# A change to a kernel

A Trainium2 kernel in Tile. Each change is traced through the code before it is run; then its result is given, and at the end why.

## The inputs

From the reference program:

~~~python
D_MODEL = 1024
BATCH = 1
SEQ = 512
DEPTH = 2
CHUNK = 64
Q_BLOCK = 128
N_HEADS = 4
HEAD_DIM = 128
BRANCH_W = N_HEADS * HEAD_DIM
RET_DK = HEAD_DIM
RET_DV = HEAD_DIM
GLA_DK = HEAD_DIM // 2
GLA_DV = HEAD_DIM
GLA_LOWRANK = 16
GLA_TAU = 16.0
FOX_D = HEAD_DIM
N_BRANCH = 3
D_FF = 2816
CONV_W = 3
ROPE_BASE = 10000.0
EPS = 1e-6
IN_SPLITS = (
    N_HEADS * RET_DK, N_HEADS * RET_DK, N_HEADS * RET_DV, N_HEADS * RET_DV,
    N_HEADS * GLA_DK, N_HEADS * GLA_DK, N_HEADS * GLA_DV, GLA_LOWRANK, N_HEADS * GLA_DV,
    N_HEADS * FOX_D, N_HEADS * FOX_D, N_HEADS * FOX_D, N_HEADS,
)
IN_W = sum(IN_SPLITS)
kernel_name = 'hybrid_ret_gla_fox_adaln_convffn'
F32 = jnp.float32
_drawn_inputs = setup_inputs
def setup_inputs(seed: int = 0) -> dict:
    key = jax.random.key(seed)
    ks = jax.random.split(key, 24)
    def nrm(k, shape, scale):
        return jax.random.normal(k, shape, F32) * scale
    L, D = DEPTH, D_MODEL
    return {
        'x': nrm(ks[0], (BATCH, SEQ, D), 1.0),
        'c': nrm(ks[1], (BATCH, D), 1.0),
        'norm1_g': 1.0 + nrm(ks[2], (L, D), 0.02),
        'norm2_g': 1.0 + nrm(ks[3], (L, D), 0.02),
        'w_ada': nrm(ks[4], (L, D, 6 * D), 0.5 * D ** -0.5),
        'b_ada': nrm(ks[5], (L, 6 * D), 0.02),
        'w_in': nrm(ks[6], (L, D, IN_W), D ** -0.5),
        'w_gla_a2': nrm(ks[7], (L, GLA_LOWRANK, N_HEADS * GLA_DK), GLA_LOWRANK ** -0.5),
        'b_gla_a': nrm(ks[8], (L, N_HEADS * GLA_DK), 0.1),
        'b_fox_f': 1.0 + nrm(ks[9], (L, N_HEADS), 0.1),
        'ret_norm_g': 1.0 + nrm(ks[10], (L, N_HEADS * RET_DV), 0.02),
        'gla_norm_g': 1.0 + nrm(ks[11], (L, GLA_DV), 0.02),
        'q_norm_g': 1.0 + nrm(ks[12], (L, FOX_D), 0.02),
        'k_norm_g': 1.0 + nrm(ks[13], (L, FOX_D), 0.02),
        'w_br': nrm(ks[14], (L, N_BRANCH, BRANCH_W, D), BRANCH_W ** -0.5),
        'w_mg': nrm(ks[15], (L, D, N_BRANCH * D), D ** -0.5),
        'b_mg': nrm(ks[16], (L, N_BRANCH * D), 0.02),
        'w_o': nrm(ks[17], (L, D, D), D ** -0.5),
        'w_up': nrm(ks[18], (L, D, 2 * D_FF), D ** -0.5),
        'w_conv': nrm(ks[19], (L, CONV_W, D_FF), CONV_W ** -0.5),
        'b_conv': nrm(ks[20], (L, D_FF), 0.02),
        'w_down': nrm(ks[21], (L, D_FF, D), D_FF ** -0.5),
    }
def setup_inputs(seed=0):
    import zlib
    import numpy as np
    out = dict(_drawn_inputs(seed))
    spreads = {}
    factors = {'norm1_g': 5.813,
     'norm2_g': 6.748,
     'b_gla_a': 7.698,
     'b_fox_f': 8.0,
     'ret_norm_g': 8.0,
     'gla_norm_g': 8.0,
     'q_norm_g': 8.0,
     'k_norm_g': 8.0,
     'b_mg': 8.0,
     'b_conv': 8.0}
    for name, (base, spread) in spreads.items():
        noise = np.random.default_rng([zlib.crc32(name.encode()), seed]).standard_normal(out[name].shape)
        drawn = base * np.exp(spread * noise) if base else spread * noise
        out[name] = jnp.asarray(drawn.astype(out[name].dtype))
    for name, factor in factors.items():
        out[name] = (out[name] * factor).astype(out[name].dtype)
    return out
~~~

## The kernel

This version passes the check below. Parts that the changes do not touch are left out, as marked.

~~~python
from contextlib import ExitStack
import concourse.bass as bass
import concourse.tile as tile
from concourse import mybir
from concourse._compat import with_exitstack
F32 = mybir.dt.float32
F32R = mybir.dt.float32r
BF16 = mybir.dt.bfloat16
AF = mybir.ActivationFunctionType
ALU = mybir.AluOpType
AX = mybir.AxisListType
E_ = ("e", 0)
P0 = ("p", 0)
P1 = ("p", 1)
P2 = ("p", 2)
L = 2
W0, W1, W2 = 10, 5, 10
K0, K1 = 2, 5
GB0 = 8
S0, S1, S2, S3 = 5, 2, 10, 8
NA = 3
D = 1024
S = 512
NH = 4
HD = 128
DFF = 2816
KD = D // 128
KFF = DFF // 128
NB = S // 128
EPS = 1e-6
GKW = 276
UW = 1024
PC = {}
# ... lines 34 to 37 left out
    _o += _w
NP = _o
CC = {}
_o = 0
for _n, _w in (("ident", 128), ("suf", 128), ("mask", 128), ("ind", 2),
               ("eps", 1), ("heps", 1), ("one", 1), ("mhalf", 1)):
    CC[_n] = (_o, _w)
    _o += _w
NC = _o
H0 = slice(0, S // 2)
H1 = slice(S // 2, S)
def _plan():
    v, w = [], [0]
    def plain(n):
        for _ in range(n):
            v.append(("r", w[0], None))
            w[0] += 1
    def pair():
        b = w[0]
        a11, a21, a12, a22 = ((b + 2 * i, b + 2 * i + 1) for i in range(4))
        for dst, src in ((a11, None), (a21, a22), (a12, None), (a21, a11), (a11, a21), (a21, a12), (a22, None)):
            for i in range(2):
                v.append(("r", dst[i], None if src is None else src[i]))
        w[0] += 8
    for _ in range(L):
        plain(8 + 3 + 2)
        pair()
        pair()
        plain(12 + 36 + 8 + 6 + 2 * (KFF - 3) + KFF)
    lim, m = [0], 0
    for t in v:
        m = max(m, t[1] + 1)
        lim.append(m)
    return v, lim
@with_exitstack
def tile_hybrid_layers(ctx: ExitStack, tc: tile.TileContext, xT, cvec, wall, wada, par, a2, cst, tabs, out):
    nc = tc.nc
    PS = bass.MemoryType.PSUM
    const = ctx.enter_context(tc.tile_pool(name="const", bufs=1))
    slots = ctx.enter_context(tc.tile_pool(name="slots", bufs=NSLOT))
    wr_p = ctx.enter_context(tc.tile_pool(name="wr", bufs=6))
    wh_p = ctx.enter_context(tc.tile_pool(name="wh", bufs=5))
    wl_p = ctx.enter_context(tc.tile_pool(name="wl", bufs=5))
    sm_p = ctx.enter_context(tc.tile_pool(name="sm", bufs=2))
    dr_p = ctx.enter_context(tc.tile_pool(name="dr", bufs=2, space=bass.MemoryType.DRAM))
    psm = ctx.enter_context(tc.tile_pool(name="psm", bufs=8 - NA, space=PS))
    psa = ctx.enter_context(tc.tile_pool(name="psa", bufs=NA, space=PS))
    V, A, G, T, Q = nc.vector, nc.scalar, nc.gpsimd, nc.tensor, nc.sync
    def slot(nm, dt=F32):
        return slots.tile([128, S], dt, tag="slot", name=nm)
    def bm(nm="bm"):
        return psm.tile([128, S], F32, tag="m", name=nm)
    live = [0]
    def free(n=1):
        live[0] -= n
    def ba(nm="ba"):
        live[0] += 1
        return psa.tile([128, S], F32, tag="a", name=nm)
    C = const.tile([128, NC], F32, tag="cst", name="cst")
    def cc(n):
        o, w = CC[n]
        return C[:, o:o + w]
    P_l = [const.tile([128, NP], F32, tag=f"par{l}", name=f"par{l}") for l in range(L)]
    def pp(l, n, i=0, w=1):
        o, _ = PC[n]
        return P_l[l][:, o + i:o + i + w]
    mod = [const.tile([128, 48], F32, tag=f"mod{l}", name=f"mod{l}") for l in range(L)]
    der = [const.tile([128, 32], F32, tag=f"der{l}", name=f"der{l}") for l in range(L)]
    a2t = [const.tile([21, 256], F32, tag=f"a2{l}", name=f"a2{l}") for l in range(L)]
    cact = const.tile([128, D], F32, tag="cact", name="cact")
    ones = const.tile([128, 128], F32, tag="ones", name="ones")
    onesr = const.tile([128, 128], F32R, tag="onesr", name="onesr")
    warm = const.tile([128, S], BF16, tag="warm", name="warm")
# ... lines 111 to 114 left out
    NU = len(plan)
    def dbg(*a):
        if DBG:
            print(*a, tickcount[0], "unit", cur[0])
    endv, accs, last = {}, [], {}
    for i, t in enumerate(plan):
        if t[2] is not None:
            accs.append((i, t[1], t[2], last.get(t[1], -1)))
        endv[t[1]] = last[t[1]] = i
    def dma_to(u, soft=False):
        while state["dma"] < wlim[min(u, NU)]:
            i = state["dma"]
            if soft and sum(endv[k] >= state["lo"] for k in range(i)) >= 6:
                return
            raw[i] = wr_p.tile([128, UW], F32, tag="wr", name="wr")
            Q.dma_start(out=raw[i], in_=wall[i])
            state["dma"] += 1
    def acc_to(u):
        while accs and accs[0][0] < u and accs[0][3] < state["lo"] and accs[0][1] in raw:
            _, dst, src, _ = accs.pop(0)
            G.dma_start(out=raw[dst], in_=wall[src], accum_op=ALU.add)
    def prep_hi(u):
        while state["prep"] < min(u, NU):
            i = state["prep"]
            dma_to(i + 1)
            acc_to(i + 1)
            hi = wh_p.tile([128, UW], F32R, tag="wh", name="wh")
            A.copy(hi, raw[plan[i][1]])
            wgt[i] = (hi, None)
            state["prep"] += 1
    def prep_lo(u):
        while state["lo"] < min(u, NU):
            i = state["lo"]
            hi = wgt[i][0]
            lo = wl_p.tile([128, UW], F32R, tag="wl", name="wl")
            V.tensor_tensor(lo, raw[plan[i][1]], hi.bitcast(F32), op=ALU.subtract)
            wgt[i] = (hi, lo)
            state["lo"] += 1
            acc_to(i + 6)
    def prep_to(u):
        prep_hi(u)
        prep_lo(u)
# ... lines 157 to 159 left out
    def ada_dma():
        if ada_jobs and not ada_raw:
            l, b, post = ada_jobs.pop(0)
            r = wr_p.tile([128, D], F32, tag="wr", name="ar")
            Q.dma_start(out=r, in_=wada[l * 48 + b])
            ada_raw.append((l, b, post, r))
    def ada_sum(l, b, r):
        V.scalar_tensor_tensor(out=r, in0=r, scalar=1.0, in1=cact, op0=ALU.mult, op1=ALU.mult,
                               accum_out=mod[l][:, b:b + 1])
    def ada_step():
        if ada_raw:
            l, b, post, r = ada_raw.pop(0)
            ada_sum(l, b, r)
            if post:
                post()
        ada_dma()
    def ada_need(l, sec):
        while any(j[:2] <= (l, sec * 8 + 7) for j in ada_raw + ada_jobs):
            ada_step()
    def ada_fin(l, sec, k0, k1):
        m = mod[l][:, sec * 8 + k0:sec * 8 + k1]
        b = pp(l, "bada", sec * 8 + k0, k1 - k0)
        if sec in (1, 4):
            V.scalar_tensor_tensor(out=m, in0=m, scalar=1.0, in1=b, op0=ALU.add, op1=ALU.add)
            V.tensor_tensor(m, m, pp(l, "g1" if sec == 1 else "g2", k0, k1 - k0), op=ALU.mult)
        else:
            V.tensor_tensor(m, m, b, op=ALU.add)
    for l in range(L):
        for sec in ((0, 1, 2, 3, 4, 5) if l else (2, 3, 4, 5)):
            for b in range(8):
                ada_jobs.append((l, sec * 8 + b, (lambda l=l, sec=sec: ada_fin(l, sec, 0, 8)) if b == 7 else None))
    def setup_layer(l):
        Q.dma_start(out=P_l[l], in_=par[l])
        Q.dma_start(out=a2t[l], in_=a2[l])
    def derive(l):
        d = der[l]
        V.tensor_scalar(d[:, 0:24], pp(l, "bmg", 0, 24), 0.5, None, op0=ALU.mult)
        V.tensor_scalar(d[:, 24:28], pp(l, "retg", 0, 4), 0.5, None, op0=ALU.mult)
        V.tensor_scalar(d[:, 28:29], pp(l, "glag"), 0.5, None, op0=ALU.mult)
        V.tensor_scalar(d[:, 29:30], pp(l, "qg"), float(HD) ** -0.5, None, op0=ALU.mult)
    pend = []
    active = []
    queue = []
    def flush():
        while pend:
            pend.pop(0)()
    def advance(kind):
        for g in list(active):
# ... lines 208 to 216 left out
            if g[1] is None:
                active.remove(g)
    def tick(n=1, fl=True):
        for g in active:
            g[2] = False
        if cool[0] > 0:
            cool[0] -= 1
        if queue and len(active) < 8 and cool[0] == 0:
            it, cool[0] = queue.pop(0)
            active.append([it, next(it), False])
        advance("e")
        if fl:
            flush()
        advance("p")
        if ada_on[0] and tickcount[0] % 2 == 1:
            ada_step()
        tickcount[0] += 1
        if DBG:
            print("T", tickcount[0], len(active), len(queue), live[0], cur[0], [g[0].__name__ for g in active])
    tickcount = [0]
    cool = [0]
    ada_on = [True]
    def drain():
        flush()
        while active or queue:
            tick(1)
    def mm3(o, wh, wl, ah, al, first, last):
        T.matmul(o, lhsT=wh, rhs=ah, start=first, stop=False)
        T.matmul(o, lhsT=wh, rhs=al, start=False, stop=False)
        T.matmul(o, lhsT=wl, rhs=ah, start=False, stop=last)
    cur = [0]
    depth = [3]
    far = [1]
    def ahead():
        prep_to(cur[0] + depth[0])
        dma_to(cur[0] + depth[0] + far[0], far[0] > 1)
    def unit():
        u = cur[0]
        prep_to(u + 1)
        cur[0] += 1
        return wgt.pop(u)
    def col_block(act, evac, half=True, ticks=1):
        ahead()
        wh, wl = unit()
        o = bm()
        for kc in range(KD):
            sl = slice(kc * 128, kc * 128 + 128)
            mm3(o, wh[:, sl], wl[:, sl], act[kc][0], act[kc][1], kc == 0, kc == KD - 1)
            if kc == 3:
                tick(ticks)
        pend.append(lambda: evac(o))
        tick(ticks, False)
    HS = (slice(0, S // 2), slice(S // 2, S))
    FULL = slice(0, S)
    def square_acc(k, acc, ts=FULL):
        if k == 0:
            A.activation(acc[:, ts], x[k][:, ts], AF.Square)
        else:
            t = slot("sq")
            A.activation(t[:, ts], x[k][:, ts], AF.Square)
            V.tensor_tensor(acc[:, ts], acc[:, ts], t[:, ts], op=ALU.add)
    class Norm:
        def __init__(self, acc):
            self.acc = acc
            self.ps = bm("nrm")
            self.pb = bm("nrmb")
            self.rb = slot("rb")
            self.v = sm_p.tile([128, 4], F32, tag="v", name="v")
            self.r = sm_p.tile([128, 4], F32, tag="r", name="r")
        def sums(self, b0, b1):
            for b in range(b0, b1):
                T.matmul(self.ps[:, b:b + 1], lhsT=self.acc[:, b * 128:b * 128 + 128], rhs=ones[:, 0:1],
                         start=True, stop=True)
            v, r = self.v[:, b0:b1], self.r[:, b0:b1]
            V.tensor_scalar(v, self.ps[:, b0:b1], 1.0 / D, EPS, op0=ALU.mult, op1=ALU.add)
            G.tensor_tensor(r, v, cc("mhalf").to_broadcast([128, b1 - b0]), op=ALU.pow)
        def spread(self, b0, b1, copy=True):
            for b in range(b0, b1):
                T.matmul(self.pb[:, b * 128:b * 128 + 128], lhsT=self.r[:, b:b + 1].to_broadcast([128, 128]),
                         rhs=cc("ident"), start=True, stop=True)
            if copy:
                self.copy(b0, b1)
        def copy(self, b0, b1):
            ts = slice(b0 * 128, b1 * 128)
            A.copy(self.rb[:, ts], self.pb[:, ts])
    def h_alloc():
        return [(slot("hhi", F32R), slot("hlo", F32R)) for _ in range(KD)]
    tks = {}
    xs = {}
    def h_a(l, sec, k, rb, h, ts):
        Acol = mod[l][:, (sec + 1) * 8 + k:(sec + 1) * 8 + k + 1]
        Bcol = mod[l][:, sec * 8 + k:sec * 8 + k + 1]
        t = tks.get((l, k)) if sec == 0 else None
        if t is None:
            t = slot("ht")
        if sec == 0:
            tks[l, k] = t
        V.scalar_tensor_tensor(out=t[:, ts], in0=x[k][:, ts], scalar=Acol, in1=rb[:, ts], op0=ALU.mult, op1=ALU.mult)
        A.activation(h[k][0][:, ts], t[:, ts], AF.Identity, bias=Bcol)
        return t
    def h_b(l, sec, k, t, h, ts):
        Bcol = mod[l][:, sec * 8 + k:sec * 8 + k + 1]
        V.scalar_tensor_tensor(out=h[k][1][:, ts], in0=t[:, ts], scalar=Bcol, in1=h[k][0][:, ts].bitcast(F32),
                               op0=ALU.add, op1=ALU.subtract)
    def ada0_load(k):
        for i in (1, 0):
            for q in range(2):
                ada0[k, i, q] = slot("ad")
                Q.dma_start(out=ada0[k, i, q], in_=wada[i * 8 + k, :, q * S:q * S + S])
    def ada0_part(kc, i):
        part = sm_p.tile([128, 2], F32, tag="part", bufs=4, name="part")
        for q in range(2):
            r = ada0[kc, i, q]
            V.scalar_tensor_tensor(out=r, in0=r, scalar=1.0, in1=cact[:, q * S:q * S + S], op0=ALU.mult,
                                   op1=ALU.mult, accum_out=part[:, q:q + 1])
        return part
    def ada0_fin(kc, i, part, E):
        m = mod[0][:, i * 8 + kc:i * 8 + kc + 1]
        E.tensor_tensor(m, part[:, 0:1], part[:, 1:2], op=ALU.add)
        E.tensor_tensor(m, m, pp(0, "bada", i * 8 + kc), op=ALU.add)
        if i:
            E.tensor_scalar(m, m, 1.0, None, op0=ALU.add)
            E.tensor_tensor(m, m, pp(0, "g1", kc), op=ALU.mult)
    def ada0_sum(kc, i, E=G):
        ada0_fin(kc, i, ada0_part(kc, i), E)
    def head_group(l, sec, nm, h, half):
        live[0] += NA
        GB = GB0 if not half else 6
        depth[0] = 1
        banks = [psa.tile([128, S], F32, tag="a", name="ga") for _ in range(NA)] + [bm() for _ in range(GB - NA)]
        got = {}
        def mms(kc, hf, bs=range(GB)):
            ts = FULL if hf is None else HS[hf]
            fl = [kc * GB + b for b in bs]
            for f in fl:
                if f // 8 not in got:
                    got[f // 8] = unit()
            for n, (wi, hi) in enumerate(((0, 0), (1, 0), (0, 1))):
                for f in fl:
                    T.matmul(banks[f % GB][:, ts], lhsT=got[f // 8][wi][:, (f % 8) * 128:(f % 8) * 128 + 128],
                                 rhs=h[kc][hi][:, ts], start=kc == 0 and hf != 1 and n == 0,
                                 stop=kc == KD - 1 and n == 2, skip_group_check=hf is not None)
# ... lines 359 to 387 left out
            def hc(n=1):
                for _ in range(n):
                    if hq:
                        kc, hf = hq.pop(0)
                        hp.append((kc, hf, h_a(l, sec, kc, nm.rb, h, HS[hf])))
                    if hp and (len(hp) > 1 or not hq):
                        kc, hf, t = hp.pop(0)
                        h_b(l, sec, kc, t, h, HS[hf])
# ... lines 396 to 415 left out
    def tail_blocks(js, n, wof, act, upd, sq, acc, nxt):
# ... lines 417 to 424 left out
                    def f(hf=hf, j=j, kc=kc):
                        wh, wl = wof(j, kc)
                        mm3(os[j, hf][:, HS[hf]], wh, wl, act[kc][0][:, HS[hf]], act[kc][1][:, HS[hf]], kc == 0, kc == n - 1)
                        if kc == n - 1:
                            upd(j, os[j, hf], HS[hf])
                            sq(j, acc, HS[hf])
# ... lines 431 to 447 left out
        return nm
    def split(src, nm, scale=None):
        hi = slot(nm + "h", F32R)
        lo = slot(nm + "l", F32R)
        if scale is None:
            A.copy(hi, src)
            V.tensor_tensor(lo, src, hi.bitcast(F32), op=ALU.subtract)
        else:
            A.activation(hi, src, AF.Copy, scale=scale)
            V.scalar_tensor_tensor(out=lo, in0=src, scalar=scale, in1=hi.bitcast(F32), op0=ALU.mult, op1=ALU.subtract)
        return hi, lo
    def layer(l, nm, h):
        R = {}
        def qk_norm(i):
# ... lines 462 to 472 left out
            y, t, v = slot("qy"), sq, slot("qv")
            A.activation(y, ps, AF.Ln, bias=cc("eps"), scale=1.0 / HD)
            A.activation(v, ps, AF.Identity, bias=cc("heps"), scale=-0.5 / HD)
            A.activation(y, y, AF.Exp, scale=-0.5)
            A.activation(t, y, AF.Square)
            G.tensor_tensor(t, t, v, op=ALU.mult)
            yield E_
            free()
            V.scalar_tensor_tensor(out=y, in0=t, scalar=1.5, in1=y, op0=ALU.add, op1=ALU.mult)
            g = der[l][:, 29:30] if i < 4 else pp(l, "kg")
            V.scalar_tensor_tensor(out=raw_t, in0=raw_t, scalar=g, in1=y, op0=ALU.mult, op1=ALU.mult)
            R["qn", i] = True
# ... lines 485 to 489 left out
        def qk_evac(i):
            def f(o):
                R["qk", i] = slot("qk")
                if i % 2:
                    A.copy(R["qk", i], o)
                else:
                    V.tensor_copy(R["qk", i], o)
                queue.append((qk_norm(i), 2))
            return f
        A.preload_act_table_set("natural_log_exp_and_others")
        for i, o in enumerate(banks):
            qk_evac(i)(o)
        cool[0] = 8
        ahead()
        free(NA)
        tabd = sm_p.tile([128, 8], F32, tag="tabd", name="tabd")
        V.tensor_tensor(tabd[:, 0:4], mod[l][:, 4:8], mod[l][:, 0:4], op=ALU.subtract)
        V.tensor_scalar(tabd[:, 4:8], mod[l][:, 4:8], -1.0, None, op0=ALU.mult)
        tt = {}
        tmid = {}
        def t_sum(k):
            ta, tb = slot("ta"), slot("tb")
            c, d = tks.pop((l, k)), tks.pop((l, k + 4))
            V.tensor_tensor(ta[:, H0], c[:, H0], c[:, H1], op=ALU.subtract)
            V.scalar_tensor_tensor(out=ta[:, H1], in0=d[:, H1], scalar=-1.0, in1=ta[:, H0], op0=ALU.mult,
# ... lines 515 to 520 left out
            A.copy(ah[:, H0], ta[:, H0])
            A.activation(ah[:, H1], ta[:, H1], AF.Identity, bias=tabd[:, 4 + k:5 + k])
            A.copy(bh, tb)
            tmid[k] = ta, tb, ah, bh
        def t_low(k):
            ta, tb, ah, bh = tmid.pop(k)
            al, bl = slot("tal", F32R), slot("tbl", F32R)
            V.tensor_tensor(al[:, H0], ta[:, H0], ah[:, H0].bitcast(F32), op=ALU.subtract)
            V.scalar_tensor_tensor(out=al[:, H1], in0=ta[:, H1], scalar=tabd[:, 4 + k:5 + k],
                                   in1=ah[:, H1].bitcast(F32), op0=ALU.add, op1=ALU.subtract)
            V.tensor_tensor(bl, tb, bh.bitcast(F32), op=ALU.subtract)
            tt[k, 1], tt[k, 2] = (ah, al, 0), (ah, al, 256)
            tt[k, 3], tt[k, 4] = (bh, bl, 0), (bh, bl, 256)
        def pair_group(done):
            flush()
            while live[0] > NA - 1:
                tick()
            q = {}
            for k in range(4):
                q[k, 11], q[k, 12] = (*h[k], 0), (*h[k], 256)
                q[k, 21], q[k, 22] = (*h[k + 4], 0), (*h[k + 4], 256)
            bA, bB = [bm(), bm()], [bm(), bm()]
            o11, o12, o21, o22 = ([slot("pr"), slot("pr")] for _ in range(4))
            def prod(banks, key, first, evac):
                us = []
                for t in range(2):
                    flush()
                    prep_lo(cur[0] + 3 - t)
                    prep_hi(cur[0] + 4 - t)
                    dma_to(cur[0] + 10, True)
                    if not t:
                        us = [unit(), unit()]
                    for k in range(4):
                        ah, al, o = q[k, key] if key > 4 else tt[k, key]
                        ts = slice(o + t * 128, o + t * 128 + 128)
                        wh, wl = us[k // 2]
                        ws = slice((k % 2) * S, (k % 2) * S + S)
                        T.matmul(banks[t], lhsT=ah[:, ts], rhs=wh[:, ws], start=first and k == 0, stop=False,
                                 skip_group_check=True)
                        T.matmul(banks[t], lhsT=ah[:, ts], rhs=wl[:, ws], start=False, stop=False,
                                 skip_group_check=True)
                        T.matmul(banks[t], lhsT=al[:, ts], rhs=wh[:, ws], start=False, stop=k == 3,
                                 skip_group_check=True)
                        if k == 1 and not t:
                            tick()
                    pend.append(lambda t=t: evac(t))
            prod(bA, 11, True, lambda t: A.copy(o11[t], bA[t]))
            prod(bB, 1, True, lambda t: A.copy(o22[t], bB[t]))
            while live[0] > NA - 1:
                tick()
            bC = [bm(), ba()]
            def e11(t):
                V.tensor_tensor(o11[t], o11[t], bC[t], op=ALU.add)
                if t:
                    free()
            prod(bC, 21, True, e11)
            prod(bA, 2, False, lambda t: A.copy(o12[t], bA[t]))
            prod(bA, 3, False, lambda t: V.scalar_tensor_tensor(out=o22[t], in0=bA[t], scalar=-1.0, in1=o22[t],
                                                                op0=ALU.mult, op1=ALU.subtract))
            prod(bB, 22, False, lambda t: V.tensor_tensor(o12[t], o12[t], bB[t], op=ALU.add))
            def e21(t):
                A.activation(o21[t], bA[t], AF.Copy, scale=-1.0)
                if t:
                    done(o11 + o12, o21 + o22)
            prod(bA, 4, False, e21)
        TS = [lambda: t_sum(0), lambda: (t_sum(1), t_low(0)), lambda: (t_sum(2), t_low(1)),
              lambda: (t_sum(3), t_low(2)), lambda: t_low(3)]
        def tok_group(nunits, kper, width, evac, extra):
            flush()
            os = [bm() for _ in range(NB)]
            k = 0
            for _ in range(nunits):
                ahead()
                extra.pop(0)()
                wh, wl = unit()
                for kk in range(min(kper, KD - k)):
                    ws = slice(kk * width, kk * width + width)
                    for b in range(NB):
                        bs = slice(b * 128, b * 128 + 128)
                        o = os[b][:, 0:width]
# ... lines 601 to 604 left out
                    if kk == 0:
                        tick()
                tick(1, False)
            for b in range(NB):
                pend.append(lambda b=b: evac(b, os[b]))
        def gk_evac(b, o):
            if b == 0:
                R["gk"] = [slot("gk"), slot("gk")]
                R["sml"] = sm_p.tile([128, NB, 20], F32, tag="sml", name="sml")
            A.copy(R["gk"][b // 2][:, (b % 2) * 256:(b % 2) * 256 + 256], o[:, 0:256])
            V.tensor_copy(R["sml"][:, b, :], o[:, 256:276])
            if b == NB - 1:
                queue.append((gates_item(), 1))
                queue.append((la_item(0), 1))
                queue.append((la_item(1), 1))
                for hh in range(NH):
                    for ib in range(NB):
                        queue.append((fox_item(hh, ib), 1 + ib // 2))
        def gates_item():
            yield P1
            ps = ba("smT")
            for b in range(NB):
                T.transpose(ps[0:20, b * 128:b * 128 + 128], in_=R["sml"][:, b, :], identity=cc("ident"))
            yield E_
            gl = slot("glrT")
            V.memset(gl[0:32, :], 1.0)
            V.tensor_copy(gl[0:20, :], ps[0:20, :])
            free()
            e = slot("fe")
            m = slot("fm")
            fb = pp(l, "foxb")[0:4]
            A.activation(e[0:4], gl[0:4], AF.Abs, bias=fb)
            A.activation(e[0:4], e[0:4], AF.Exp, scale=-1.0)
            A.activation(e[0:4], e[0:4], AF.Ln, bias=cc("one")[0:4])
            V.tensor_scalar(m[0:4], gl[0:4], fb, 0.0, op0=ALU.add, op1=ALU.min)
            yield E_
            R["glrT"] = gl
            V.tensor_tensor(m[0:4], m[0:4], e[0:4], op=ALU.subtract)
            V.memset(e[0:4], 1.0)
            cum = slot("cum")
            V.tensor_tensor_scan(cum[0:4], e[0:4], m[0:4], 0.0, op0=ALU.mult, op1=ALU.add)
            yield P1
            pc = ba("cumc")
            for b in range(NB):
                T.transpose(pc[:, b * 4:b * 4 + 4], in_=cum[0:4, b * 128:b * 128 + 128],
                            identity=cc("ident")[0:4, 0:4])
            cd = dr_p.tile([NH, S], F32, tag="cumd", name="cumd")
            G.dma_start(out=cd, in_=cum[0:NH])
            cb = [slot("cumb") for _ in range(NH)]
            for hh in range(NH):
                G.dma_start(out=cb[hh], in_=cd[hh:hh + 1, None, :].to_broadcast([1, 128, S]))
            yield E_
            R["cumc"] = sm_p.tile([128, 16], F32, tag="cumc", name="cumc")
            V.tensor_copy(R["cumc"], pc[:, 0:16])
            free()
            R["cumb"] = cb
# ... lines 661 to 663 left out
        def la_item(bp):
            yield ("p", 1, lambda: ["glrT" in R])
            ps = ba("la")
            for j in range(2):
                b = 2 * bp + j
                T.matmul(ps[:, j * 256:j * 256 + 256], lhsT=R["glrT"][0:21, b * 128:b * 128 + 128], rhs=a2t[l],
                         start=True, stop=True)
            yield E_
            e, la = slot("lae"), slot("la")
            A.activation(e, ps, AF.Abs)
            A.activation(e, e, AF.Exp, scale=-1.0)
            A.activation(e, e, AF.Ln, bias=cc("one"))
            V.tensor_scalar(la, ps, 0.0, None, op0=ALU.min)
            free()
            yield E_
            V.tensor_tensor(la, la, e, op=ALU.subtract)
            yield P2
            pS, pa = ba("laS"), ba("lan")
            for j in range(2):
                T.matmul(pS[:, j * 256:j * 256 + 256], lhsT=cc("suf"), rhs=la[:, j * 256:j * 256 + 256],
                         start=True, stop=True)
            for p in range(2):
                for j in range(2):
                    o = p * 4 + j * 2
                    T.matmul(pa[:, o:o + 2], lhsT=la[:, j * 256 + p * 128:j * 256 + p * 128 + 128], rhs=cc("ind"),
                             start=True, stop=True)
            yield E_
            A.activation(e, pS, AF.Exp, scale=1.0 / 16.0)
            an = sm_p.tile([128, 8], F32, tag=f"an{bp}", name="an")
            A.activation(an, pa[:, 0:8], AF.Exp, scale=1.0 / 16.0)
            R["an"][bp] = an
            free(2)
            yield E_
            V.tensor_tensor(e, e, R["gk"][bp], op=ALU.mult)
            R["kd"][bp] = e
        def fox_item(hh, ib):
            w = (ib + 1) * 128
            qn, kn = R["qk", hh], R["qk", 4 + hh]
            yield ("p", 1, lambda: [("qn", hh) in R, ("qn", 4 + hh) in R, "cumb" in R, ("fv", NB - 1) in R])
            ps = ba("fs")
            T.matmul(ps[:, 0:w], lhsT=qn[:, ib * 128:w], rhs=kn[:, 0:w], start=True, stop=True)
            yield E_
            lt = slot("fl")
            st = sm_p.tile([128, 3], F32, tag="fst", bufs=6, name="fst")
            V.scalar_tensor_tensor(out=lt[:, 0:w], in0=ps[:, 0:w], scalar=R["cumc"][:, ib * 4 + hh:ib * 4 + hh + 1],
                                   in1=R["cumb"][hh][:, 0:w], op0=ALU.add, op1=ALU.subtract)
            V.tensor_tensor(lt[:, w - 128:w], lt[:, w - 128:w], cc("mask"), op=ALU.add)
            V.tensor_reduce(st[:, 0:1], lt[:, 0:w], axis=AX.X, op=ALU.max, negate=True)
            free()
            A.activation(lt[:, 0:w], lt[:, 0:w], AF.Exp, bias=st[:, 0:1], accum_out=st[:, 1:2])
            yield E_
            V.reciprocal(st[:, 2:3], st[:, 1:2])
            A.activation(lt[:, 0:w], lt[:, 0:w], AF.Copy, scale=st[:, 2:3])
            yield P1
            pt = ba("fT")
            for j in range(ib + 1):
                T.transpose(pt[:, j * 128:j * 128 + 128], in_=lt[:, j * 128:j * 128 + 128], identity=cc("ident"))
            yield E_
            pT = slot("fpT")
            A.copy(pT[:, 0:w], pt[:, 0:w])
            free()
            yield P0 if ib else P1
            if ib == 0:
                R["fo", hh] = ba("fo")
            po = R["fo", hh]
            for j in range(ib + 1):
                T.matmul(po[:, ib * 128:ib * 128 + 128], lhsT=R["fv", j][:, hh * 128:hh * 128 + 128],
                         rhs=pT[:, j * 128:j * 128 + 128], start=j == 0, stop=j == ib)
            if ib < NB - 1:
                return
            yield E_
            R["br", 2, hh] = split(po, "fb")
            free()
        def rot_evac(nm, i):
            def f(o):
                r = slot(nm)
                t = slot("rt")
                V.tensor_tensor(t[0:64], o[64:128], R["sin"][0:64], op=ALU.mult)
                V.tensor_tensor(t[64:128], o[0:64], R["sin"][64:128], op=ALU.mult)
                V.tensor_tensor(r, o, R["cos"], op=ALU.mult)
                G.tensor_tensor(r, r, t, op=ALU.add)
                R[nm, i] = r
            return f
        def gate_evac(nm, i):
            def f(o):
                g = slot(nm)
                A.activation(g, o, AF.Tanh, scale=0.5)
                V.scalar_tensor_tensor(out=g, in0=g, scalar=1.0, in1=o, op0=ALU.add, op1=ALU.mult)
                R[nm, i] = g
            return f
        def gq_evac(i):
            def f(o):
                R["gq", i] = slot("gq")
                A.activation(R["gq", i], o, AF.Copy, scale=0.125)
            return f
        R["st"] = {}
        def kv_item(p, half):
# ... lines 761 to 774 left out
            for c in range(4):
                n = half * 4 + c
                o = st[:, c * 128:c * 128 + 128]
                if n == 0:
                    V.tensor_copy(o, pk[0][:, 0:128])
                else:
                    pv = st[:, (c - 1) * 128:c * 128] if c else R["st"][p, half - 1][:, 384:512]
                    j = p * 4 + c
                    V.scalar_tensor_tensor(out=o, in0=pv, scalar=R["an"][half][:, j:j + 1],
                                           in1=pk[c % 2][:, c * 128:c * 128 + 128], op0=ALU.mult, op1=ALU.add)
            free(2)
            R["std", p, half] = True
        def head_out(br, hh, os, rs, mean, gain, gate):
            for b in range(NB):
                o = os[:, b * 128:b * 128 + 128]
                if mean is None:
                    V.tensor_scalar(o, o, rs[:, b:b + 1], None, op0=ALU.mult)
                else:
                    V.tensor_scalar(o, o, mean[:, b:b + 1], rs[:, b:b + 1], op0=ALU.add, op1=ALU.mult)
                    V.tensor_tensor(o, o, gate[b][:, hh * 128:hh * 128 + 128], op=ALU.mult)
            yield P1
            pt = ba("oT")
            for b in range(NB):
                T.transpose(pt[:, b * 128:b * 128 + 128], in_=os[:, b * 128:b * 128 + 128], identity=cc("ident"))
            yield E_
            if mean is not None:
                R["br", br, hh] = split(pt, "ob", gain)
                free()
                return
            V.scalar_tensor_tensor(out=os, in0=pt, scalar=gain, in1=gate, op0=ALU.mult, op1=ALU.mult)
            free()
            yield E_
            R["br", br, hh] = split(os, "ob")
        def gla_item(hh):
            p, e = hh // 2, hh % 2
            yield ("p", 1, lambda: [("std", p, 1) in R, ("gq", p) in R])
            po = ba("go")
            for n in range(8):
                r0 = (n % 2) * 64
                T.matmul(po[r0:r0 + 64, (n // 2) * 128:(n // 2) * 128 + 128],
                         lhsT=R["gq", p][e * 64:e * 64 + 64, n * 64:n * 64 + 64],
                         rhs=R["st"][p, n // 4][e * 64:e * 64 + 64, (n % 4) * 128:(n % 4) * 128 + 128],
                         start=True, stop=True)
            yield E_
            os, dump = slot("gos"), slot("gsq")
            st = sm_p.tile([128, 8], F32, tag="gst", bufs=4, name="gst")
            for b in range(NB):
                A.activation(dump[:, b * 128:b * 128 + 128], po[:, b * 128:b * 128 + 128], AF.Square,
                             accum_out=st[:, b:b + 1])
            V.tensor_copy(os, po)
            free()
            yield E_
            V.tensor_scalar(st[:, 0:4], st[:, 0:4], 1.0 / HD, EPS, op0=ALU.mult, op1=ALU.add)
            G.tensor_tensor(st[:, 4:8], st[:, 0:4], cc("mhalf").to_broadcast([128, 4]), op=ALU.pow)
            yield ("e", 0, lambda: [("gg", hh) in R])
            yield from head_out(1, hh, os, st[:, 4:8], None, der[l][:, 28:29], R["gg", hh])
        def ret_item(hh, jb):
            w = S - jb * 128
            yield ("p", 1, lambda: [("rq", hh) in R, ("rk", hh) in R, ("rv", NB - 1) in R, ("dec", hh) in R])
            ps = ba("rs")
            T.matmul(ps[:, 0:w], lhsT=R["rk", hh][:, jb * 128:jb * 128 + 128], rhs=R["rq", hh][:, jb * 128:S],
                     start=True, stop=True)
            yield E_
            pt = slot("rP")
            V.tensor_tensor(pt[:, 0:w], ps[:, 0:w], R["dec", hh][:, 0:w], op=ALU.mult)
            R["rP", hh, jb] = pt
            free()
            yield P0 if jb else P1
            if jb == 0:
                R["ro", hh] = ba("ro")
            po = R["ro", hh]
            for j in range(jb + 1):
                T.matmul(po[:, jb * 128:jb * 128 + 128],
                         lhsT=R["rP", hh, j][:, (jb - j) * 128:(jb - j) * 128 + 128],
                         rhs=R["rv", j][:, hh * 128:hh * 128 + 128], start=j == 0, stop=j == jb)
            if jb < NB - 1:
                return
            yield E_
            os, dump = slot("ros"), slot("rsq")
            st = sm_p.tile([128, 12], F32, tag="rst", bufs=4, name="rst")
            for b in range(NB):
                A.activation(os[:, b * 128:b * 128 + 128], po[:, b * 128:b * 128 + 128], AF.Identity,
                             accum_out=st[:, b:b + 1])
            free()
            yield E_
            V.tensor_scalar(st[:, 0:4], st[:, 0:4], -1.0 / HD, None, op0=ALU.mult)
            for b in range(NB):
                A.activation(dump[:, b * 128:b * 128 + 128], os[:, b * 128:b * 128 + 128], AF.Square,
                             bias=st[:, b:b + 1], accum_out=st[:, 4 + b:5 + b])
            yield E_
            V.tensor_scalar(st[:, 4:8], st[:, 4:8], 1.0 / HD, EPS, op0=ALU.mult, op1=ALU.add)
            G.tensor_tensor(st[:, 8:12], st[:, 4:8], cc("mhalf").to_broadcast([128, 4]), op=ALU.pow)
            yield from head_out(0, hh, os, st[:, 8:12], st[:, 0:4], der[l][:, 24 + hh:25 + hh], R["rg"])
        for i in range(len(banks), 8):
            col_block(h, qk_evac(i))
        far[0] = 3
        tok_group(3, 3, GKW, gk_evac, TS)
        col_block(h, gq_evac(0))
        TS.pop(0)()
        col_block(h, gq_evac(1))
        for f in TS:
            f()
        def fg_done(f, g):
            for b in range(NB):
                R["fv", b], R["gv", b] = f[b], g[b]
            for p in range(2):
                for half in range(2):
                    queue.append((kv_item(p, half), 1))
        def r_done(v, g):
            R["rg"] = []
            for b in range(NB):
                t = slot("rg")
                A.activation(t, g[b], AF.Tanh, scale=0.5)
                V.scalar_tensor_tensor(out=t, in0=t, scalar=1.0, in1=g[b], op0=ALU.add, op1=ALU.mult)
                R["rv", b] = v[b]
                R["rg"].append(t)
        pair_group(fg_done)
        R["cos"], R["sin"] = slot("cos"), slot("sin")
        Q.dma_start(out=R["cos"], in_=tabs[0])
        Q.dma_start(out=R["sin"], in_=tabs[1])
        pair_group(r_done)
        tt.clear()
        far[0] = 1
        for i in range(4):
            col_block(h, rot_evac("rq", i))
        for i in range(4):
            col_block(h, rot_evac("rk", i))
        for hh in range(NH):
            R["dec", hh] = slot("dec")
            Q.dma_start(out=R["dec", hh], in_=tabs[2 + hh])
        for hh in range(NH):
            for jb in range(NB):
                queue.append((ret_item(hh, jb), 1))
        for i in range(4):
            col_block(h, gate_evac("gg", i))
        for hh in range(NH):
            queue.append((gla_item(hh), 2))
        ada_on[0] = True
        mixed = [None] * KD
        ma = [None] * KD
        order = (2, 0, 1)
        for bi, br in enumerate(order):
            dbg("mg", bi, br)
            if bi == 2:
                for k in range(KD):
                    x[k] = slot("x")
                    Q.dma_start(out=x[k], in_=xT[k * 128:k * 128 + 128, :] if l == 0 else xs[k])
                for _ in range(200):
                    if not (queue or active):
                        break
                    tick()
            while ("br", br, NH - 1) not in R:
                tick()
            dbg("mg start", bi, br)
            for pr in range(KD // 2):
                gts = {}
                def sg_evac(i, j, gts=gts):
                    def f(o):
                        g = slot("mg")
                        A.activation(g, o, AF.Tanh, scale=0.5, bias=der[l][:, i * 8 + j:i * 8 + j + 1])
                        gts[j] = g
                    return f
                for j in (2 * pr, 2 * pr + 1):
                    col_block(h, sg_evac(br, j))
                ahead()
                wh, wl = unit()
                for jj in range(2):
                    j = 2 * pr + jj
                    o = bm()
                    for kc in range(NH):
                        sl = slice((jj * 4 + kc) * 128, (jj * 4 + kc) * 128 + 128)
                        bh, bl = R["br", br, kc]
                        mm3(o, wh[:, sl], wl[:, sl], bh, bl, kc == 0, kc == NH - 1)
                    def y_evac(o=o, j=j, bi=bi, gts=gts):
                        if bi == 0:
                            mixed[j] = slot("mix")
                            V.scalar_tensor_tensor(out=mixed[j], in0=gts[j], scalar=1.0, in1=o, op0=ALU.add,
                                                   op1=ALU.mult)
                        else:
                            g = gts[j]
                            V.scalar_tensor_tensor(out=g, in0=g, scalar=1.0, in1=o, op0=ALU.add, op1=ALU.mult)
                            V.tensor_tensor(mixed[j], mixed[j], g, op=ALU.add)
                            if bi == 2:
                                ma[j] = split(mixed[j], "mx", 0.5)
                    if jj:
                        tick(1, False)
                    pend.append(y_evac)
        flush()
        drain()
        h.clear()
        def updater(sec):
            def f(j, o, ts=FULL):
                V.scalar_tensor_tensor(out=x[j][:, ts], in0=o[:, ts], scalar=mod[l][:, sec * 8 + j:sec * 8 + j + 1],
                                       in1=x[j][:, ts], op0=ALU.mult, op1=ALU.add)
            return f
# ... lines 970 to 972 left out
        NT = 3
        for j in range(KD - NT):
            def up_evac(o, j=j):
                upd(j, o)
                square_acc(j, acc2)
# ... lines 978 to 986 left out
        def first_h(sec, ll, hh):
            return lambda nm: h_b(ll, sec, 0, h_a(ll, sec, 0, nm.rb, hh, HS[0]), hh, HS[0])
        nm2 = tail_blocks(range(KD - NT, KD), KD,
                          lambda j, kc: (tw[j][0][:, kc * 128:kc * 128 + 128], tw[j][1][:, kc * 128:kc * 128 + 128]),
                          ma, upd, square_acc, acc2, first_h(3, l, h2))
        act = [None] * KFF
        def ff_evac(j, pu, pg):
            t = slot("fu")
            A.activation(t, pu, AF.Identity, bias=pp(l, "cb", j), scale=pp(l, "cw2", j))
            V.scalar_tensor_tensor(out=t[:, 1:S], in0=pu[:, 0:S - 1], scalar=pp(l, "cw1", j), in1=t[:, 1:S],
                                   op0=ALU.mult, op1=ALU.add)
            V.scalar_tensor_tensor(out=t[:, 2:S], in0=pu[:, 0:S - 2], scalar=pp(l, "cw0", j), in1=t[:, 2:S],
                                   op0=ALU.mult, op1=ALU.add)
            A.activation(t, t, AF.Silu)
            V.tensor_tensor(t, t, pg, op=ALU.mult)
            act[j] = split(t, "fa")
# ... lines 1003 to 1009 left out
            def pu_evac(o, hold=hold):
                hold["u"] = o
            def pg_evac(o, hold=hold, j=j):
                ff_evac(j, hold["u"], o)
# ... lines 1014 to 1018 left out
        def upd5(j, o, ts=FULL):
            upd5x(j, o, ts)
            if l < L - 1:
                if j not in xs:
                    xs[j] = dr_p.tile([128, S], F32, tag=f"xs{j}", bufs=1, name="xs")
                G.dma_start(out=xs[j][:, ts], in_=x[j][:, ts])
# ... lines 1025 to 1028 left out
        def wd(j, kc):
            f = j * KFF + kc
            if f // 8 not in got:
                ahead()
                got[f // 8] = unit()
            sl = slice((f % 8) * 128, (f % 8) * 128 + 128)
            return got[f // 8][0][:, sl], got[f // 8][1][:, sl]
        def store(j, ts=FULL):
            Q.dma_start(out=out[j * 128:j * 128 + 128, ts], in_=x[j][:, ts])
# ... lines 1038 to 1044 left out
            def dn_evac(o=o, j=j):
                upd5(j, o)
                if last:
                    store(j)
                else:
                    square_acc(j, acc3)
# ... lines 1051 to 1069 left out
        Q.dma_start(out=C, in_=cst)
# ... lines 1071 to 1076 left out
        def heat(n):
            for _ in range(n):
                T.matmul(wps, lhsT=warm[:, 0:128], rhs=warm, start=True, stop=True)
# ... lines 1080 to 1099 left out
NSLOT = 65
DBG = 0
def _layout(inputs):
# ... lines 1103 to 1106 left out
    o = 0
    for n, w in (("rq", 512), ("rk", 512), ("rv", 512), ("rg", 512), ("gq", 256), ("gk", 256), ("gv", 512),
                 ("glr", 16), ("gg", 512), ("fq", 512), ("fk", 512), ("fv", 512), ("ff", 4)):
        offs[n] = (o, o + w)
        o += w
    def blk(w, j):
        m = w[:, j * 128:(j + 1) * 128]
        return m.reshape(-1, 128, 128)
    units = []
    def put(tiles):
        units.append(np.concatenate(list(tiles), axis=1))
    for l in range(L):
        sec = {n: w_in[l][:, a:b] for n, (a, b) in offs.items()}
        qk = np.concatenate([sec["fq"], sec["fk"]], axis=1)
        gb = 6 if l else GB0
        flat = [blk(qk, b)[k] for k in range(KD) for b in range(gb)]
        for i in range(0, len(flat), 8):
            put(flat[i:i + 8])
        for b in range(gb, 8):
            put(blk(qk, b))
        def tok(w, kper):
            wd = w.shape[1]
            for k0 in range(0, KD, kper):
                t = [w[k * 128:(k + 1) * 128] for k in range(k0, min(k0 + kper, KD))]
                n = sum(a.shape[1] for a in t)
                if n < UW:
                    t.append(np.zeros((128, UW - n), np.float32))
                put(t)
        def cols(w):
            for j in range(w.shape[1] // 128):
                put(blk(w, j))
        def quarters(a, b):
            hk = KD // 2
            for w, k0 in ((a, 0), (b, 0), (a, hk), (b, hk)):
                for k in (k0, k0 + 2):
                    put([w[k * 128:k * 128 + 128], w[k * 128 + 128:k * 128 + 256]])
        tok(np.concatenate([sec["gk"], sec["ff"], sec["glr"]], axis=1), 3)
        cols(sec["gq"])
        quarters(sec["fv"], sec["gv"])
        quarters(sec["rv"], sec["rg"])
        cols(sec["rq"])
        cols(sec["rk"])
        cols(sec["gg"])
        for br in (2, 0, 1):
            wg = f["w_mg"][l][:, br * D:(br + 1) * D]
            wb = f["w_br"][l, br]
            for pr in range(KD // 2):
                put(blk(wg, 2 * pr))
                put(blk(wg, 2 * pr + 1))
                put(list(blk(wb, 2 * pr)) + list(blk(wb, 2 * pr + 1)))
        cols(f["w_o"][l])
        wu = f["w_up"][l][:, :DFF]
        wg = f["w_up"][l][:, DFF:]
        grp = [blk(w, j) for j in range(3) for w in (wu, wg)]
        flat = [grp[b][k] for k in range(KD) for b in range(6)]
        for i in range(0, 48, 8):
            put(flat[i:i + 8])
        for j in range(3, KFF):
            put(blk(wu, j))
            put(blk(wg, j))
        tiles = [t for j in range(KD) for t in blk(f["w_down"][l], j)]
        for i in range(0, len(tiles), 8):
            put(tiles[i:i + 8])
    wall = np.stack(units)
    wada = np.ascontiguousarray(f["w_ada"].transpose(0, 2, 1)).reshape(L * 48, 128, D)
    par = np.zeros((L, 128, NP), np.float32)
    def pcol(l, n, v):
        a, w = PC[n]
        par[l, :, a:a + w] = v.reshape(w, 128).T
# ... lines 1176 to 1192 left out
    def cput(n, v):
        a, w = CC[n]
        cst[:, a:a + w] = v
    ar = np.arange(128)
    same = (ar[:, None] // 64) == (ar[None, :] // 64)
# ... lines 1198 to 1208 left out
    cos, sin = np.cos(ang), np.sin(ang)
    tabs = np.zeros((6, 128, S), np.float32)
    tabs[0] = np.concatenate([cos, cos])
    tabs[1] = np.concatenate([-sin, sin])
# ... lines 1213 to 1217 left out
    for hh in range(NH):
        dec = np.where(intra, np.exp(np.abs(i - j) * lg[hh]), np.where(later, np.exp((i - j) * lg[hh]), 0.0))
# ... lines 1220 to 1224 left out
def kernel(**inputs):
# ... lines 1226 to 1232 left out
    args = [nc.dram_tensor(n, a.shape, _mybir.dt.from_np(a.dtype), kind="ExternalInput").ap() for n, a in arrays.items()]
    out = nc.dram_tensor("out", (D, S), _mybir.dt.float32, kind="ExternalOutput").ap()
# ... lines 1235 to 1239 left out
~~~

## The check

Each version is built for the chip and then run in the instruction-level simulator with its race detector on. The run must end, and the outputs must be finite and agree with the reference within bounds. A version can fail by a data race, a semaphore race, a deadlock, NaN or inf, wrong values, a read of memory that it has not written, or a refusal by the build. The simulator fills memory that was never written with NaN and refuses most reads of bytes that still belong to an earlier tile. Tile gives a tile its slot at its first write; tiles of one tag take their slots in the order in which the code first writes them, while other ready work may be reordered; a deadlock over slots is found when the kernel is built.

## Change 1, to the kernel above

~~~diff
--- before.py
+++ after.py
@@ -62,8 +62,9 @@
     for _ in range(L):
         plain(8 + 3 + 2)
         pair()
+        plain(12)
         pair()
-        plain(12 + 36 + 8 + 6 + 2 * (KFF - 3) + KFF)
+        plain(36 + 8 + 6 + 2 * (KFF - 3) + KFF)
     lim, m = [0], 0
     for t in v:
         m = max(m, t[1] + 1)
@@ -499,7 +500,7 @@
         A.preload_act_table_set("natural_log_exp_and_others")
         for i, o in enumerate(banks):
             qk_evac(i)(o)
-        cool[0] = 8
+        cool[0] = 12 if l else 8
         ahead()
         free(NA)
         tabd = sm_p.tile([128, 8], F32, tag="tabd", name="tabd")
@@ -531,7 +532,7 @@
             V.tensor_tensor(bl, tb, bh.bitcast(F32), op=ALU.subtract)
             tt[k, 1], tt[k, 2] = (ah, al, 0), (ah, al, 256)
             tt[k, 3], tt[k, 4] = (bh, bl, 0), (bh, bl, 256)
-        def pair_group(done):
+        def pair_group(done, nt):
             flush()
             while live[0] > NA - 1:
                 tick()
@@ -561,7 +562,7 @@
                                  skip_group_check=True)
                         T.matmul(banks[t], lhsT=al[:, ts], rhs=wh[:, ws], start=False, stop=k == 3,
                                  skip_group_check=True)
-                        if k == 1 and not t:
+                        if k == 1 and t < nt:
                             tick()
                     pend.append(lambda t=t: evac(t))
             prod(bA, 11, True, lambda t: A.copy(o11[t], bA[t]))
@@ -828,7 +829,13 @@
             G.tensor_tensor(st[:, 4:8], st[:, 0:4], cc("mhalf").to_broadcast([128, 4]), op=ALU.pow)
             yield ("e", 0, lambda: [("gg", hh) in R])
             yield from head_out(1, hh, os, st[:, 4:8], None, der[l][:, 28:29], R["gg", hh])
+        def dec_load(hh):
+            if hh < NH and ("dec", hh) not in R:
+                R["dec", hh] = slot("dec")
+                Q.dma_start(out=R["dec", hh], in_=tabs[2 + hh])
         def ret_item(hh, jb):
+            if jb == 2:
+                dec_load(hh + 1)
             w = S - jb * 128
             yield ("p", 1, lambda: [("rq", hh) in R, ("rk", hh) in R, ("rv", NB - 1) in R, ("dec", hh) in R])
             ps = ba("rs")
@@ -888,31 +895,29 @@
                 V.scalar_tensor_tensor(out=t, in0=t, scalar=1.0, in1=g[b], op0=ALU.add, op1=ALU.mult)
                 R["rv", b] = v[b]
                 R["rg"].append(t)
-        pair_group(fg_done)
+        pair_group(fg_done, 1)
         R["cos"], R["sin"] = slot("cos"), slot("sin")
         Q.dma_start(out=R["cos"], in_=tabs[0])
         Q.dma_start(out=R["sin"], in_=tabs[1])
-        pair_group(r_done)
-        tt.clear()
-        far[0] = 1
         for i in range(4):
             col_block(h, rot_evac("rq", i))
         for i in range(4):
             col_block(h, rot_evac("rk", i))
-        for hh in range(NH):
-            R["dec", hh] = slot("dec")
-            Q.dma_start(out=R["dec", hh], in_=tabs[2 + hh])
-        for hh in range(NH):
-            for jb in range(NB):
-                queue.append((ret_item(hh, jb), 1))
         for i in range(4):
             col_block(h, gate_evac("gg", i))
         for hh in range(NH):
             queue.append((gla_item(hh), 2))
+        pair_group(r_done, 2)
+        tt.clear()
+        dec_load(0)
+        far[0] = 1
+        for hh in range(NH):
+            for jb in range(NB):
+                queue.append((ret_item(hh, jb), 1))
         ada_on[0] = True
         mixed = [None] * KD
         ma = [None] * KD
-        order = (2, 0, 1)
+        order = (2, 1, 0)
         for bi, br in enumerate(order):
             dbg("mg", bi, br)
             if bi == 2:
@@ -1143,11 +1148,11 @@
         tok(np.concatenate([sec["gk"], sec["ff"], sec["glr"]], axis=1), 3)
         cols(sec["gq"])
         quarters(sec["fv"], sec["gv"])
-        quarters(sec["rv"], sec["rg"])
         cols(sec["rq"])
         cols(sec["rk"])
         cols(sec["gg"])
-        for br in (2, 0, 1):
+        quarters(sec["rv"], sec["rg"])
+        for br in (2, 1, 0):
             wg = f["w_mg"][l][:, br * D:(br + 1) * D]
             wb = f["w_br"][l, br]
             for pr in range(KD // 2):
~~~

### Trace

1. Hunks in order.
 - `_plan`: `plain(12)` moves between the two `pair()` calls.
 - `cool[0] = 12 if l else 8`: delays the first queue pop in layer 1.
 - `pair_group(done, nt)`: the mid-product tick happens for `t < nt`.
 - `dec_load(hh)`: one "slot" tile loaded by `Q.dma_start` from `tabs[2 + hh]`, called from `ret_item` at `jb == 2`.
 - Layer body: the twelve `col_block` calls for rq, rk and gg, and the queueing of `gla_item`, come before the second `pair_group`. `tt.clear()`, `far[0] = 1` and the ret queueing follow it. `order` becomes `(2, 1, 0)`.
 - `_layout`: `quarters(sec["rv"], sec["rg"])` moves behind gg, and the branch loop becomes `(2, 1, 0)`.
 - The shared resources touched are tag "slot" (65 buffers of 2 KiB), tag "a" (3 banks) and the weight-unit order.

2. Do the unit streams agree? The plan per layer is 13 plain, pair, 12 plain, pair, 36 plain and so on. The layout is 8 + 3 + 2, quarters fv/gv, rq 4, rk 4, gg 4, quarters rv/rg, then branches at 12 units each, 36. The body consumes them in the same order: `pair_group(fg_done, 1)`, twelve `col_block`, `pair_group(r_done, 2)`, branches 2, 1, 0. A pair has 14 virtual units over 8 wall units, and `prod` runs seven times with two `unit()` calls each: 14. The counts agree.

3. Can `dec` be read before it is written? `ret_item(hh, jb)` yields on `("dec", hh) in R`. `dec_load(0)` runs before the ret items are queued. `next(it)` on `ret_item(0, 2)` runs `dec_load(1)`, and so on up to `dec_load(4)`, which `hh < NH` stops. The queue is first in, first out, so the load for a head is traced before that head's items start. The key is set only alongside the DMA into the tile, and Tile orders the read after it. Closed.

4. Does reordering the branches starve anything? `while ("br", br, NH - 1) not in R: tick()` now waits for gla second and ret third. The gla items are queued before the ret items and need `("std", p, 1)` and `("gg", hh)`. The kv items stand before them, and gg is evacuated earlier. At `bi == 2`, up to 200 ticks drain the queue. No circular wait appears at this level. `cos` and `sin` are still loaded before the first `rot_evac`.

5. How many slot tiles must live together once rq, rk and gg come before the second pair? First, the tick clock. In layer 0 `cool[0]` is 8 after the head group. `tok_group` gives about 6 ticks (part of it is left out), the two gq blocks 4, and the first `pair_group` 7 with `nt = 1` (seven products), plus any ticks of its `live` loops. That is about tick 17. Twelve `col_block` calls at two ticks each run to about tick 41.

6. Queue pops over those ticks. The first `qk_norm` pops near tick 8, and eight of them at spacing 2 end near 22. `gates_item` and two `la_item` come at about 24 to 26. The fox items take 1 + 1 + 2 + 2 = 6 ticks a head: head 0 at 27, 28, 29, 31; head 1 at 33 to 37; head 2 at 39 to 43; head 3 at 45 to 49. The kv items stand behind all sixteen fox items, so they start no earlier than about tick 51. That is inside the second `pair_group`, whose `nt = 2` gives 14 ticks. The limits of eight active items and three "a" banks can only make this later; extra ticks of the `live` loops make it slightly earlier.

7. Slot tiles live in code order near the last rk and gg evacuations (ticks 33 to 41):
 - `h`: 8 pairs, 16 tiles, read by the second pair and by the merge blocks.
 - `tt`: ah, al, bh, bl for four k, 16 tiles, read by `prod(bB, 1, ...)` through `prod(bA, 4, ...)` of the second pair.
 - `R["qk", i]`: 8, turning into two `br` tiles for each finished head.
 - `R["fv", b]` and `R["gv", b]`: 8, from `done(o11 + o12, o21 + o22)`. fv is read by fox through head 3; gv by the kv items, whose matmuls are left out.
 - `kd` (earlier `gk`): 2, for the kv items. `gq`: 2, read by `gla_item`.
 - `rq` and `rk`: 8. `gg`: 4.
 This sums to 16 + 16 + 8 + 8 + 2 + 2 + 8 + 4 = 64. `cumb` adds 4, less one for each finished head: one or two by tick 41. The total is 66 or 67 before any `lt`, `pT` or `rt` temporary, against `NSLOT = 65`.

8. Does the same count contradict the passing version? There, the second pair ran near tick 17, before rq, rk, gg and cumb: 16 + 16 + 8 + 8 + 2 + 2 + cos and sin 2 = 54, plus four to eight `pr` tiles and the qk_norm temporaries, near 65. After it, `tt` was dead: at the last gg evacuation near tick 48 it held 16 + 8 + 8 + 2 + 2 + rv/rg 8 + rq/rk 8 + dec 4 + gg 4 = 60, plus about two cumb and temporaries. That is tight but feasible. The change keeps 16 `tt` tiles in place of 12 (rv/rg and dec), seven ticks earlier in the fox sequence. So the counts are consistent, and the new one is larger by about five.

9. Is being over 65 in code order really a stall, or can reordering release something? Suppose the next first write, a gg tile or a fox `lt`, needs a slot. Slots of one tag are taken in code order.
 - `tt` is freed only by the second pair. Product 2 reuses `bA`, which needs `A.copy(o11[t], bA[t])`, and the `pr` tiles are later slot first writes.
 - `qk`, `cumb` and `fv` are freed by fox items, which need `lt` and `pT`: again later slots.
 - `gv` and `kd` are freed by kv items, whose printed tail frees two "a" banks. Those banks come behind the fox items' "a" banks in their own tag order, and the fox items are held on slots.
 - `h` lasts through the merge, and `gq` and `gg` until gla, which follows kv.
 So each release waits for a slot first write that stands behind the blocked one.

10. Could the later part relieve it in time? The extra ticks of `nt = 2` and the lazy `dec_load` act only after the second pair has begun or ended, and four more `pr` tiles (o11, o22) come before product 2 releases the first eight `tt` tiles. In layer 1, `cool[0] = 12` offsets the four ticks of its two extra qk blocks, so the pop times match layer 0.

11. Other places. The PSUM tags are unchanged: `pair_group` takes five `bm` and one `ba` after `while live[0] > NA - 1: tick()`. With `nt = 2`, a tick can fall within the second product half and flush `pend`, which runs `evac(0)` while `banks[1]` is accumulating. That is a different tile and bank, so nothing collides. For `bC`, the `live` loop runs before `ba()`, while a tick inside products 11 and 1 comes before it; nothing fails there on the printed lines.

12. Weighing. Unit order, the `dec` producer and the branch order close. The slot count does not: about 66 or 67 long-lived tiles plus temporaries against 65, with releases that need later slots. The parts left out (`advance`, `kv_item`, tick counts in `tok_group`) could shift the clock by some ticks, so the margin is not certain. The forecast is a slot deadlock found at the build; no numerical fault precedes it.

Verdict before the run: it deadlocks (chance of passing: 36 in 100).

### Result

The version deadlocked.

~~~text
DeadlockException: Deadlock detected!
Tile cumb_1616 (needed by I-1620, InstDMACopy from kernel.py::656) is waiting for a slot of tag 'slot' of pool 'slots' (bufs=65); all of that tag's slots are held by cos_1320, cumb_1613, cumb_1614, cumb_1615, gk_889, gk_890, gq_955, gq_979, hhi_123, hhi_125, hhi_127, hhi_129, hhi_131, hhi_133, hhi_135, hhi_137, hlo_124, hlo_126, hlo_128, hlo_130, hlo_132, hlo_134, hlo_136, hlo_138, la_1595, la_1601, lae_1594, lae_1600, pr_985, pr_986, pr_987, pr_988, pr_989, pr_990, pr_991, pr_992, qk_673, qk_675, qk_677, qk_679, qk_681, qk_683, qk_685, qk_687, rq_1395, rq_1450, rq_1503, rq_1570, sin_1321, tah [cut]
Tile wr_1891 (needed by I-1892, InstDMACopy from kernel.py::131) is waiting for a slot of tag 'wr' (without tag= or offset=, a tile's tag is its name) of pool 'wr' (bufs=6); all of that tag's slots are held by wr_1486, wr_1549, wr_1625, wr_1690, wr_1761, wr_1823.
Tile lan_1679 (needed by I-1682, InstMatmult from kernel.py::689) is waiting for a slot of tag 'a' of pool 'psa' (bufs=3); all of that tag's slots are held by fs_1650, fs_1652, laS_1678.
If the tiles on a line above must be live at the same time, raise bufs= for their tag or give some of them another tag.
  line 1240, in kernel: with _tile.TileContext(nc) as tc:
~~~

## Why change 1 failed

Another version passed the same check. Against the failing version (the hunks that bear on the fault; 6 others are left out):

~~~diff
--- before.py
+++ after.py
@@ -62,9 +64,8 @@
     for _ in range(L):
         plain(8 + 3 + 2)
         pair()
-        plain(12)
         pair()
-        plain(36 + 8 + 6 + 2 * (KFF - 3) + KFF)
+        plain(12 + 36 + 8 + 6 + 2 * (KFF - 3) + KFF)
     lim, m = [0], 0
     for t in v:
         m = max(m, t[1] + 1)
@@ -895,29 +889,31 @@
                 V.scalar_tensor_tensor(out=t, in0=t, scalar=1.0, in1=g[b], op0=ALU.add, op1=ALU.mult)
                 R["rv", b] = v[b]
                 R["rg"].append(t)
-        pair_group(fg_done, 1)
+        pair_group(fg_done, [1] * 7)
         R["cos"], R["sin"] = slot("cos"), slot("sin")
         Q.dma_start(out=R["cos"], in_=tabs[0])
         Q.dma_start(out=R["sin"], in_=tabs[1])
+        pair_group(r_done, [1] * 4 + [2] * 3)
+        tt.clear()
+        far[0] = 1
         for i in range(4):
             col_block(h, rot_evac("rq", i))
         for i in range(4):
             col_block(h, rot_evac("rk", i))
+        for hh in range(NH):
+            R["dec", hh] = slot("dec")
+            Q.dma_start(out=R["dec", hh], in_=tabs[2 + hh])
+        for hh in range(NH):
+            for jb in range(NB):
+                queue.append((ret_item(hh, jb), 1))
         for i in range(4):
             col_block(h, gate_evac("gg", i))
         for hh in range(NH):
             queue.append((gla_item(hh), 2))
-        pair_group(r_done, 2)
-        tt.clear()
-        dec_load(0)
-        far[0] = 1
-        for hh in range(NH):
-            for jb in range(NB):
-                queue.append((ret_item(hh, jb), 1))
         ada_on[0] = True
         mixed = [None] * KD
         ma = [None] * KD
-        order = (2, 1, 0)
+        order = (2, 0, 1)
         for bi, br in enumerate(order):
             dbg("mg", bi, br)
             if bi == 2:
@@ -1148,16 +1143,16 @@
         tok(np.concatenate([sec["gk"], sec["ff"], sec["glr"]], axis=1), 3)
         cols(sec["gq"])
         quarters(sec["fv"], sec["gv"])
+        quarters(sec["rv"], sec["rg"])
         cols(sec["rq"])
         cols(sec["rk"])
         cols(sec["gg"])
-        quarters(sec["rv"], sec["rg"])
-        for br in (2, 1, 0):
+        for br in (2, 0, 1):
             wg = f["w_mg"][l][:, br * D:(br + 1) * D]
             wb = f["w_br"][l, br]
-            for pr in range(KD // 2):
-                put(blk(wg, 2 * pr))
-                put(blk(wg, 2 * pr + 1))
+            for pr, gs in enumerate(MG0 if br == 2 else MG1):
+                for j in gs:
+                    put(blk(wg, j))
                 put(list(blk(wb, 2 * pr)) + list(blk(wb, 2 * pr + 1)))
         cols(f["w_o"][l])
         wu = f["w_up"][l][:, :DFF]
~~~

The second `pair_group` was moved behind the rq, rk and gg blocks, so the tiles it reads and frees outlive the fox setup. The first line of the message shows it. 49 holders are printed: 16 `hhi`/`hlo`, 8 `qk`, 8 `pr`, 2 `gk`, 2 `gq`, `cos`, `sin`, 4 `rq`, 2 `la`, 2 `lae`, 3 `cumb`. The list is cut off at `tah`; the 16 `tt` tiles would complete it exactly: 65. The fourth `cumb` has no slot.

Nothing can release one. `tt` waits for the second pair, whose units and slots come later. `gk` and `la` wait for `la_item`, and `lae` stays on after it as `kd`; the `lan` of `la_item` lacks a bank of tag "a": two are held by `fs`. Those fox items must read `cumb` and write `lt`, a later slot. The `wr` line is likely a consequence.

The deciding rule is Tile's: a tag has `bufs` slots, taken in the order of first writes (the stated check and the message).

The repair puts `pair_group(r_done, ...)` and `tt.clear()` back before the rq blocks, with `_plan` and `_layout` to match, so `tt` is finished before any `rq` is written. That removes the cause. The original kernel was protected by the same order. Six other hunks of the repair are not printed, and no run shows the move back alone.

On a chip. The build stops while the instructions are being ordered, so no program exists and nothing reaches a chip.

The trace in hindsight. Steps 7 to 9 decided it: `tt` kept alive across the rq blocks against 65 slots, with releases behind later slot writes.

Step 7 counts at too late a point: "near the last rk and gg evacuations (ticks 33 to 41)". The message shows four `rq`, no `rk` or `gg`, and three `cumb` with the fourth waiting. Its list gives "2" for `kd` or `gk`, where at the earlier point the message holds `gk`, `lae` and `la`, six. It also leaves out `cos` and `sin`, which the rk evacuations still read.

Step 9 is false in "a gg tile or a fox `lt`": the first waiter is `cumb`. It misses the `lan` bank link.

Step 11 is false in that the new tick "runs `evac(0)` while `banks[1]` is accumulating": the `flush()` at the head of the second half has already run it. Its conclusion, that nothing collides, is not affected.

Steps 5 and 6 rested on the partly left-out `tok_group` and `advance`. The open doubt over the clock is settled: the shortage came earlier.

To carry over. When a block that releases many tiles of a nearly full tag is moved behind blocks that write new ones, count the holders at every first write between, queued items' temporaries and banks included.
